# A change to a kernel

A Trainium2 kernel in raw Bass. Each change is traced through the code before it is run; then its result is given, and at the end why.

## The inputs

From the reference program:

~~~python
D_MODEL = 1024
BATCH = 1
SEQ = 128
DEPTH = 1
DEC_BATCH = 1
DEC_SEQ = 512
PAST_LEN = 128
GRID_W = 64
HEAD_DIM = 64
N_Q_HEADS = 8
N_KV_HEADS = 2
GQA_GROUP = N_Q_HEADS // N_KV_HEADS
D_ATTN = N_Q_HEADS * HEAD_DIM
D_KV = N_KV_HEADS * HEAD_DIM
RWKV_HEAD = 64
N_RWKV_HEADS = 8
D_RWKV = N_RWKV_HEADS * RWKV_HEAD
DECAY_LORA = 32
AAA_LORA = 32
GATE_LORA = 96
D_RWKV_IN = 3 * D_RWKV + 2 * DECAY_LORA + 2 * AAA_LORA + GATE_LORA
D_IN = D_ATTN + 2 * D_KV + D_RWKV_IN
D_MIX = D_ATTN + D_RWKV
RWKV_SPLITS = [D_RWKV, 2 * D_RWKV, 3 * D_RWKV, 3 * D_RWKV + 2 * DECAY_LORA, 3 * D_RWKV + 2 * DECAY_LORA + 2 * AAA_LORA]
N_GROUPS = 4
EXPERTS_PER_GROUP = 4
N_EXPERTS = N_GROUPS * EXPERTS_PER_GROUP
TOP_K_FINE = 2
D_EXPERT = 512
Q_BLOCK = 128
ROPE_THETA = 10000.0
NORM_EPS = 1e-6
GN_EPS = 64e-5
DECAY_SCALE = 0.6065306597
kernel_name = 'hymba_gqa_rwkv7_hmoe_diffusion_step'
~~~

The reference program's inputs, by name, type and shape:

~~~text
x_prompt: float32 [1, 128, 1024]
x_sample: float32 [1, 512, 1024]
cache_k: float32 [1, 1, 128, 2, 64]
cache_v: float32 [1, 1, 128, 2, 64]
state_rwkv: float32 [1, 1, 2, 8, 64, 64]
c: float32 [1, 1024]
c_ctx: float32 [1024]
w_mod: float32 [1, 1024, 6144]
b_mod: float32 [1, 6144]
norm1_g: float32 [1, 1024]
norm2_g: float32 [1, 1024]
w_in: float32 [1, 1024, 2528]
mu_shift: float32 [1, 2, 1760]
q_norm_g: float32 [1, 64]
k_norm_g: float32 [1, 64]
w0: float32 [1, 2, 512]
w_lora_up: float32 [1, 2, 32, 512]
a0: float32 [1, 2, 512]
a_lora_up: float32 [1, 2, 32, 512]
g_lora_up: float32 [1, 96, 512]
k_k: float32 [1, 512]
k_a: float32 [1, 512]
r_k: float32 [1, 8, 64]
ln_x_g: float32 [1, 512]
ln_x_b: float32 [1, 512]
w_out: float32 [1, 1024, 1024]
router_c: float32 [1, 1024, 4]
router_c_b: float32 [1, 4]
router_f: float32 [1, 1024, 16]
router_f_b: float32 [1, 16]
exp_gate: float32 [1, 16, 1024, 512]
exp_up: float32 [1, 16, 1024, 512]
exp_down: float32 [1, 16, 512, 1024]
~~~

## The kernel

This version passes the check below. Parts that the changes do not touch are left out, as marked.

~~~python
from contextlib import ExitStack
import numpy as np
import concourse.bass as bass
from concourse import mybir
F32 = mybir.dt.float32
I32 = mybir.dt.int32
ACT = mybir.ActivationFunctionType
ALU = mybir.AluOpType
AX = mybir.AxisListType
P = 128
D = 1024
KT = D // P
T_CTX, T_LAT = 128, 512
T = T_CTX + T_LAT
NTT = T // P
HD = 64
NQ, NKV = 8, 2
D_ATTN = NQ * HD
D_KV = NKV * HD
D_QKV = D_ATTN + 2 * D_KV
PAST = 128
D_RWKV = 512
NC4 = D_RWKV // P
LORA_IN = 128
GATE_LORA = 96
NET = 14
C = 64
NCH = T // C
# ... lines 29 to 32 left out
CAPQ = (4, 3, 5, 2, 2, 4, 2, 2, 4, 3, 3, 3, 3, 4, 2, 2)
# ... lines 34 to 43 left out
_CONST = {}
def _const_cols():
    at = 0
# ... lines 47 to 51 left out
        _CONST[name] = (at, n)
# ... lines 53 to 113 left out
        self.eng, self.sem, self.n = eng, sem, 0
# ... lines 115 to 118 left out
def build(nc, x_prompt, x_sample, cache_k, cache_v, state_rwkv, c, c_ctx, w_mod, b_mod, norm1_g, norm2_g, w_in,
# ... lines 120 to 123 left out
    with ctx:
        phase_sems = []
        def sem(name):
            one = nc.alloc_semaphore(name)
            phase_sems.append(one)
            return one
        top = [0]
        arena = ctx.enter_context(nc.sbuf_tensor("arena", [P, 53000], F32))
        ps = ctx.enter_context(nc.psum_tensor("ps", [P, 8, 512], F32))
        def view(at, *shape):
            n = int(np.prod(shape))
            assert at + n <= 53000, (at, n)
            v = arena[:, at:at + n]
            if len(shape) == 1:
                return v
            names = "abcdef"[:len(shape)]
            return v.rearrange("p (%s) -> p %s" % (" ".join(names), " ".join(names)), **dict(zip(names, shape)))
# ... lines 141 to 156 left out
        rope_c, rope_s = cst("rope_c", 4, HD), cst("rope_s", 4, HD)
# ... lines 158 to 161 left out
        a0v = take(2, NC4)
        kkv, kav, ka1v, rkv, lngv, lnbv = (take(NC4) for _ in range(6))
        gq, gk = take(HD), take(HD)
        LORA_AT = top[0]
        lora_w = take(D_RWKV)
        take(D_RWKV)
        lora_a = take(D_RWKV)
# ... lines 169 to 178 left out
        vcache = take(P)
# ... lines 180 to 183 left out
        CB = top[0]
        rws = view(CB, NET, T)
        qk = view(CB + NET * T, NTT, D_ATTN + D_KV)
        vv = view(CB + NET * T + NTT * (D_ATTN + D_KV), NTT, D_KV)
        R = CB + NET * T + NTT * D_QKV
        attn_d = nc.dram_tensor("attn_scratch", (P, NC4 * T), F32, kind="Internal").ap()
        bonus_d = nc.dram_tensor("bonus_scratch", (P, NC4 * T), F32, kind="Internal").ap()
# ... lines 191 to 194 left out
        at = R
# ... lines 196 to 229 left out
        def chunk_of(what):
# ... lines 231 to 234 left out
            lo, hi = ((0, 512), (512, 768))[j] if kind == "qkv" else (768 + 512 * j, min(768 + 512 * (j + 1), 2528))
# ... lines 236 to 246 left out
        mod_cp, mod2_mm, mod2_cp, red_mm, row_ok, row_tmp = (sem(n) for n in (
# ... lines 248 to 257 left out
        qkv_mm, q_ok, kv_ok, rw_mm, raw_ok, shift_ok = (sem(n) for n in ("qkv_mm", "q_ok", "kv_ok", "rw_mm", "raw_ok", "shift_ok"))
        st_cv, raw_zero = sem("st_cv"), sem("raw_zero")
        dve1, act1, pool1 = sem("dve1"), sem("act1"), sem("pool1")
        at = max(at, MIX_SUMS_END)
# ... lines 262 to 265 left out
        lw_in = view(CB + NET * T + NCH * NC4 * C, T)
        ksq = view(R + NTT * D + 640, NC4, T)
        rk40 = view(LORA_AT + 3 * D_RWKV, P)
        ksq_ok, n_mm, n_ok, nstd_ok, rec_ok, tanh_ok, ones_row = (sem(n) for n in (
            "ksq_ok", "n_mm", "n_ok", "nstd_ok", "rec_ok", "tanh_ok", "ones_row"))
        qT, kT = view(R, 4, T), view(R + 4 * T, T + PAST)
        rot1, rot2 = [htmp.rearrange("p a n -> p (a n)")[:, 640 * i:640 * i + 640] for i in range(2)]
        qn = view(R + NTT * D, NTT, 640)
        sq = qn
        hss, hrs = view(R + NTT * D + 3200, NTT, 10), view(R + NTT * D + 3250, NTT, 10)
        sq_ok, hss_ok, hstd_ok, qn_ok, kc_out, tq_mm, tq_ok = (sem(n) for n in (
            "sq_ok", "hss_ok", "hstd_ok", "qn_ok", "kc_out", "tq_mm", "tq_ok"))
        assert at <= 53000, at
# ... lines 279 to 285 stand in the diff
            (mu[:, 0, 0:13], col(mu_shift[0, 0, 0:13 * P])), (mu[:, 1, 0:13], col(mu_shift[0, 1, 0:13 * P])),
            (mu[0:96, 0, 13:14], mu_shift[0, 0, 13 * P:].rearrange("(p a) -> p a", a=1)),
            (mu[0:96, 1, 13:14], mu_shift[0, 1, 13 * P:].rearrange("(p a) -> p a", a=1)),
        ]
        small = [
            (kkv, col(k_k[0])), (kav, col(k_a[0])), (rkv, col(r_k[0].rearrange("h k -> (h k)"))),
# ... lines 292 to 301 left out
        for z in range(2):
            small += [(a0v[:, z, :], col(a0[0, z]))]
        def decay_logits(pe, tt):
            if tt == 0:
                pe.wait_ge(tanh_ok, 3)
                pe.wait_ge(ones_row, 2)
            if tt >= 2:
                pe.wait_ge(sigw_ok, 2 * tt - 2)
            for z in range(2):
                r_ = slice(64 * z, 64 * z + 33)
                pe.matmul(ps[:, 4 + 2 * (tt % 2) + z, :], lw_in[r_, tt * P:(tt + 1) * P], lora_w[r_, :], start=True, stop=True).then_inc(wl_mm, 1)
# ... lines 313 to 318 stand in the diff
                for tt in range(NTT):
                    src_x = x_prompt[0] if tt == 0 else x_sample[0, (tt - 1) * P:tt * P, :]
                    sp.dma_start(xs[:, tt, :], src_x).then_inc(ld_x[tt], 16)
                for n, (what, slot) in enumerate(order1):
                    src, w = chunk_of(what)
                    if held_by[what]:
# ... lines 325 to 327 left out
                        elif kind == "qkv":
# ... lines 329 to 377 left out
            def _(act):
# ... lines 379 to 402 left out
                def low_out(n):
                    m, e = width_of(E_ORDER[n]), E_ORDER[n]
                    act.wait_ge(rw_mm, n + 1)
                    for cc, (raw_at, t0, bank, w) in enumerate(((1, 0, 2 + n, T_CTX), (130, T_CTX, n, T_LAT))):
                        act.activation(raw[0:m, n, raw_at:raw_at + w], ps[0:m, bank, 0:w], ACT.Identity, bias=low_c[0:m, n, cc:cc + 1])
                        ins = act.activation(rws[0:m, e, t0:t0 + w], ps[0:m, bank, 0:w], ACT.Identity, bias=low_m[0:m, n, cc:cc + 1],
                                             scale=mu_c0[0:m, e:e + 1])
# ... lines 410 to 437 left out
                def qk_turned(tt):
                    act.wait_ge(tq_mm, tt + 1)
                    if tt == 0:
                        act.activation(kT[:, T:T + PAST], ps[:, 6, P:2 * P], ACT.Copy)
                    act.activation(kT[:, tt * P:(tt + 1) * P], ps[:, 6, 0:P], ACT.Copy)
                    act.activation(qT[:, :, tt * P:(tt + 1) * P], ps[:, 7, :].rearrange("p (j t) -> p j t", t=P),
                                   ACT.Copy).then_inc(tq_ok, 1)
# ... lines 445 to 450 stand in the diff
                    act.activation(raw[0:m, u, 1:129], ps[0:m, 2 + u, 0:T_CTX], ACT.Copy)
                    act.activation(raw[0:m, u, 130:642], ps[0:m, u, :], ACT.Copy)
                    act.activation(rws[0:m, e, 0:T_CTX], ps[0:m, 2 + u, 0:T_CTX], ACT.Copy, scale=mu_c0[0:m, e:e + 1])
                    act.activation(rws[0:m, e, T_CTX:], ps[0:m, u, :], ACT.Copy, scale=mu_c0[0:m, e:e + 1]).then_inc(raw_ok, 1)
                    if n - N_LOW < NTT:
                        qk_turned(n - N_LOW)
                    if n in COPY_AT:
                        g = COPY_AT[n]
                        act.wait_ge(mod2_mm, 4 * g + 4)
                        act.activation(modrow[:, g, :], ps[:, 4 + g, :], ACT.Copy).then_inc(mod2_cp, 1)
                    if n == 7:
                        act.wait_ge(qn_ok, NTT)
                        act.wait_ge(shift_ok, 2)
                        act.activation(gate_in[0:GATE_LORA, :], gate_in[0:GATE_LORA, :], ACT.Sigmoid)
                        for z in range(2):
                            act.activation(lw_in[64 * z:64 * z + 32, :], lora_in[32 * z:32 * z + 32, :], ACT.Tanh).then_inc(tanh_ok, 1)
                        act.wait_ge(tanh_ok, 2)
                        act.activation(lora_in[0:64, :], lora_in[64:128, :], ACT.Copy).then_inc(tanh_ok, 1)
                    if n == 10:
                        act.wait_ge(shift_ok, 10)
                        act.wait_ge(tq_mm, NTT)
                        for c4 in range(NC4):
                            act.activation(ksq[:, c4, :], rws[:, 4 + c4, :], ACT.Square, scale=kkv[:, c4:c4 + 1]).then_inc(ksq_ok, 1)
# ... lines 474 to 483 stand in the diff
                def scaled(tt):
                    one = slice(tt, tt + 1)
                    dve.wait_ge(act1, tt + 1)
                    dve.tensor_scalar(ssq[:, one], ssq[:, one], 1.0 / D, EPS, ALU.mult, ALU.add).then_inc(var_ok, 1)
# ... lines 488 to 533 left out
                def mixed(n):
                    e = E_ORDER[n]
                    m = width_of(e)
                    dve.wait_ge(raw_ok, n + 1)
                    r_, o = raw[0:m, n % 2, :], rws[0:m, e, :]
                    for k, off in ((0, 0), (1, 2)):
                        for (a, b), base in (((0, T_CTX), 0), ((T_CTX, T), T_CTX + 1)):
                            ins = dve.scalar_tensor_tensor(o[:, a:b], r_[:, base + off:base + off + b - a],
                                                           mu[0:m, k, e:e + 1], o[:, a:b], ALU.mult, ALU.add)
                            if k == 1 and a:
                                ins.then_inc(shift_ok, 1)
                            else:
                                ch(ins)
# ... lines 547 to 586 left out
                def turned_heads(tt):
                    x = qn[:, tt, :]
                    xh = x.rearrange("p (h d) -> p h d", d=HD)
                    q_out = x[:, 0:512].rearrange("p (j g d) -> p g j d", g=2, d=HD)
                    r1 = rot1.rearrange("p (h d) -> p h d", d=HD)
                    ch(dve.tensor_tensor(r1, qk[:, tt, :].rearrange("p (h d) -> p h d", d=HD),
                                         hrs[:, tt, :].unsqueeze(2).to_broadcast([P, 10, HD]), ALU.mult))
                    if tt == 0:
                        for g in range(2):
                            dve.tensor_tensor(q_out[:, g], r1[:, 4 * g:4 * g + 4], gq.unsqueeze(1).to_broadcast([P, 4, HD]), ALU.mult)
                        dve.tensor_tensor(xh[:, 8:10], r1[:, 8:10], gk.unsqueeze(1).to_broadcast([P, 2, HD]), ALU.mult).then_inc(qn_ok, 1)
                        dve.wait_ge(qn_ok, 1)
                        return
                    dve.tensor_tensor(xh[:, 0:8], r1[:, 0:8], gq.unsqueeze(1).to_broadcast([P, 8, HD]), ALU.mult)
                    ch(dve.tensor_tensor(xh[:, 8:10], r1[:, 8:10], gk.unsqueeze(1).to_broadcast([P, 2, HD]), ALU.mult))
                    cosb = rope_c[:, tt - 1, :].unsqueeze(1).to_broadcast([P, 10, HD])
                    dve.tensor_tensor(r1, xh, cosb, ALU.mult)
                    x4 = x.rearrange("p (h a d) -> p h a d", a=4, d=16)
                    o4 = rot2.rearrange("p (h a d) -> p h a d", a=4, d=16)
                    s4 = rope_s[:, tt - 1, :].rearrange("p (a d) -> p a d", a=4)
                    for k in range(4):
                        ins = dve.tensor_tensor(o4[:, :, k, :], x4[:, :, k ^ 1, :],
                                                s4[:, k, :].unsqueeze(1).to_broadcast([P, 10, 16]), ALU.mult)
                    ch(ins)
                    r2 = rot2.rearrange("p (h d) -> p h d", d=HD)
                    for g in range(2):
                        dve.tensor_tensor(q_out[:, g], r1[:, 4 * g:4 * g + 4], r2[:, 4 * g:4 * g + 4], ALU.add)
                    dve.tensor_tensor(xh[:, 8:10], r1[:, 8:10], r2[:, 8:10], ALU.add).then_inc(qn_ok, 1)
# ... lines 615 to 631 stand in the diff
                        if g == 0:
                            dve.tensor_tensor(row, ps[0:8, 6, :], brow2[0:8, g, :], ALU.add).then_inc(row_ok, 1)
                        else:
                            dve.wait_ge(ld_g2, 32)
                            dve.scalar_tensor_tensor(row, ps[0:8, 6, :], gain_rows[0:8, :], brow2[0:8, g, :], ALU.add, ALU.add).then_inc(row_tmp, 1)
                            dve.wait_ge(row_tmp, 1)
                            dve.tensor_tensor(row, row, g2row[0:8, :], ALU.mult).then_inc(row_ok, 1)
# ... lines 639 to 644 stand in the diff
                    pe.wait_ge(ld_ring[slot_of(what)], landed(what))
                    for k in range(KT):
                        g = k % 4
                        mm = pe.matmul(ps[32 * g:32 * g + 32, bank, :], cond32[:, k, 3 - row:35 - row], ring_of(what)[:, k, :],
# ... lines 649 to 729 left out
                def reduce_rows(g):
                    pe.wait_ge(mod2_cp, g + 1)
                    pe.wait_ge(ld_const2, 16)
                    if g:
                        pe.wait_ge(row_ok, g)
                    else:
                        pe.wait_ge(tq_ok, NTT)
                    pe.matmul(ps[0:8, 6, :], eye32[:, 0:8], modrow[:, g, :], start=True, stop=True).then_inc(red_mm, 1)
                def mod2(J):
                    four_columns(4 + J // 4, ("mod2", J), J % 4, J % 4 == 0, J % 4 == 3).then_inc(mod2_mm, 1)
                def turn_values(tt):
                    if tt >= 2:
                        pe.wait_ge(vt_ok, tt - 1)
# ... lines 743 to 748 stand in the diff
                    pe.wait_ge(ksq_ok, NC4)
                    for tt in range(NTT):
                        for c4 in range(NC4):
                            mm = pe.matmul(ps[32 * c4:32 * c4 + 32, 7, 0:P], nsel[:, 8 - 2 * tt:40 - 2 * tt], ksq[:, c4, tt * P:(tt + 1) * P],
                                           start=(tt == 0), stop=(tt == NTT - 1))
                    mm.then_inc(n_mm, 1)
# ... lines 755 to 767 left out
                for n, e in list(enumerate(E_ORDER))[N_LOW:]:
# ... lines 769 to 771 left out
                    u = n % 2
                    pe.wait_ge(raw_ok, n - 1)
                    for lo, hi, b in ((T_CTX, T, u), (0, T_CTX, 2 + u)):
# ... lines 775 to 892 stand in the diff
                for e in ZERO_LATE:
                    zero_region(sp, e, zrow)
                sp.dma_start(xg_d[SPARE_ROW:, :].rearrange("p (h n) -> p h n", n=512), zrow.unsqueeze(1).to_broadcast([P, 2, 512])).then_inc(z_done, 16)
                sp.dma_start(yg_d[STORED * P:, :].rearrange("(p b) (h n) -> p (b h) n", p=P, n=512),
                             zrow.unsqueeze(1).to_broadcast([P, 4, 512])).then_inc(z_done, 16)
                sp.wait_ge(z_done, 16 * (NE + 2))
            @block.gpsimd
            def _(pool):
                for u in range(2):
                    pool.wait_ge(st_row[u], 32)
                pool.memset(zrow, 0.0).then_inc(z_again, 1)
                pool.wait_ge(kkb_mm, NC4)
                pool.dma_start(mask_s.rearrange("p z a n -> p (z a n)"), consts[:, NCONST:NCONST + 8 * C]).then_inc(ld_mask, 16)
                pool.wait_ge(ld_mask, 16)
            @block.tensor
            def _(pe):
                def bonus_sums(c4):
# ... lines 910 to 922 stand in the diff
                        mm = pe.matmul(ps[:, tt // 4, (tt % 4) * P:(tt % 4 + 1) * P], bsel[32 * c4:32 * c4 + 32, tt],
# ... lines 924 to 943 stand in the diff
                        pe.wait_ge(siga_ok, 2 * NC4)
                    else:
                        pe.wait_ge(exps_ok, 2 * n + p)
                    for i, tt in enumerate(ROUND[p]):
                        mm = pe.matmul(ps[:, 7, i * P:(i + 1) * P], sigT[:, z, tt, c4 * P:(c4 + 1) * P], upto[:, z], start=True, stop=True)
                    mm.then_inc(cs_mm, 1)
                def scores(i):
                    L, j = PAIRS2[i]
# ... lines 952 to 958 stand in the diff
                    for g in range(2):
                        pe.matmul(ps[:, 2 * g + 1, 0:PAST], group(qT, g)[:, j, tok], group(kT, g)[:, T:T + PAST],
                                  start=True, stop=True).then_inc(s_mm, 1)
                def ctx_scores(g):
                    if g == 0:
                        pe.wait_ge(exps_ok, 4 * NC4)
                    else:
                        pe.wait_ge(cexp_ok, 4)
                    for j in range(4):
                        mm = pe.matmul(ps[:, 7, j * P:(j + 1) * P], group(qT, g)[:, j, 0:P], group(kT, g)[:, 0:P], start=True, stop=True)
                    mm.then_inc(xs_mm, 1)
                def turn(i, g):
                    n = 2 * i + g
                    pe.wait_ge(exp_ok, n + 1)
                    if n:
                        pe.wait_ge(pt_ok, n)
                    else:
                        pe.wait_ge(siga_ok, 2 * NC4)
# ... lines 977 to 979 left out
                    if k >= 0:
                        pe.wait_ge(inv_ok, k + 1)
                        for y in range(2):
                            mm = pe.matmul(ps[64 * y:64 * y + 64, 5, P:2 * P], rinv[:, 2 * k + y:2 * k + y + 1].to_broadcast([P, HD]), ident,
                                           start=True, stop=True)
                    mm.then_inc(pt_mm, 1)
                def values(i):
                    L, j = PAIRS2[i]
                    pe.wait_ge(pt_ok, 2 * i + 2)
                    if i:
                        pe.wait_ge(ev_ok, i)
                    for y in range(5):
                        for g in range(2):
# ... lines 993 to 1009 stand in the diff
                for i in range(NP2):
                    turn(i, 0)
                    if i + 1 < NP2:
                        scores(i + 1)
                    turn(i, 1)
                    if i == NP2 - 1:
                        pe.wait_ge(ops_done, 2 * NC4)
                        pe.wait_ge(exp_ok, 2 * NP2)
                        for n in range(4):
                            diag_blocks(pe, n, (n - n % 2, n - n % 2 + 1), n % 2).then_inc(first_mm, 1)
                    if i < NP2 - 2:
# ... lines 1021 to 1025 left out
                pe.wait_ge(cnorm_ok, 1)
                pe.wait_ge(pt_ok, 2 * NP2)
# ... lines 1028 to 1030 left out
                mm.then_inc(ct_mm, 1)
                values(NP2 - 1)
                pe.wait_ge(ct_ok, 1)
                for g in range(2):
                    mm = pe.matmul(ps[64 * g:64 * g + 64, 7, :], vv[:, 0, HD * g:HD * g + HD], probT_c[:, g].rearrange("p j t -> p (j t)"),
                                   start=True, stop=True)
                mm.then_inc(cpv_mm, 1)
            @block.scalar
            def _(act):
                def decays(k):
                    act.wait_ge(wl_mm, k + 1)
                    act.activation(sigT[:, k % 2, k // 2, :], ps[:, 4 + k % 4, :], ACT.Sigmoid).then_inc(sigw_ok, 1)
                def rates(c4):
# ... lines 1044 to 1050 stand in the diff
                        act.activation(part(z, K_, c4), part(z, B_, c4), ACT.Identity, bias=ka1v[:, c4:c4 + 1],
                                       scale=kav[:, c4:c4 + 1]).then_inc(kf_ok, 1)
                def exps(n, p):
                    c4, z = n // 2, 1 - n % 2
                    act.wait_ge(cs_mm, 2 * n + p + 1)
                    if n >= 2 and p == 0:
                        act.wait_ge(ops_done, n - 1)
                    last = C - 1 if z == 0 else 0
                    lo, hi = 2 * ROUND[p][0], 2 * ROUND[p][-1] + 2
                    sums = ps[:, 7, 0:(hi - lo) * C].rearrange("p (c t) -> p c t", t=C)
                    act.activation(part(z, R_, c4)[:, lo:hi], sums, ACT.Exp, scale=-DS)
                    act.activation(pc_all[:, z, c4, lo:hi], sums[:, :, last], ACT.Exp, scale=-DS)
                    act.activation(by_chunk(t_ei[n % 2])[:, lo:hi], sums, ACT.Exp, scale=DS).then_inc(exps_ok, 1)
                def ctx_exps(g):
                    act.wait_ge(cmax_ok, g + 1)
                    for j in range(4):
                        m = 32 + 4 * g + j
                        act.activation(prob_c[:, g, j], ps[:, 7, j * P:(j + 1) * P], ACT.Exp, bias=negmax[:, m:m + 1],
                                       accum_out=rsum[:, m:m + 1]).then_inc(cexp_ok, 1)
# ... lines 1070 to 1097 left out
                for i in range(NP2):
# ... lines 1099 to 1110 left out
                    if i in (5, 9, 13):
                        act.wait_ge(ev_ok, i - 1)
                        attn_store(i // 4, i // 4 - 1)
                for n in range(0, 4, 2):
                    act.wait_ge(first_mm, n + 2)
                    diag_out(act, Mx, slice(n, n + 2), n).then_inc(first_out, 1)
                ctx_exps(1)
                act.wait_ge(ct_mm, 1)
                act.activation(probT_c.rearrange("p g j t -> p g (j t)"), ps[:, 4:6, :], ACT.Copy).then_inc(ct_ok, 1)
                act.wait_ge(ev_ok, NP2)
                attn_store(NLAT, NLAT - 1)
                act.wait_ge(cpv_mm, 1)
                act.wait_ge(st_aT[0], 32)
                act.activation(attnT[0], ps[:, 7, :].rearrange("p (j t) -> p j t", t=P), ACT.Copy).then_inc(at_ok, 1)
                act.wait_ge(at_ok, 1)
                attn_store(0, NLAT)
                act.wait_ge(st_bo, 16)
                act.wait_ge(st_aT[0], 32)
                act.wait_ge(st_aT[1], 16)
# ... lines 1130 to 1139 stand in the diff
                    dve.wait_ge(bo_mm, c4 + 1)
# ... lines 1141 to 1146 stand in the diff
                    c4, z = n // 2, 1 - n % 2
                    kk, ei = part(0, A_, c4), by_chunk(t_ei[n % 2])
                    R__, B__, K__, A__ = (part(z, i, c4) for i in (R_, B_, K_, A_))
                    if k == 0:
                        dve.wait_ge(siga_ok, 2 * c4 + 2)
                        dve.wait_ge(kf_ok, 2 * c4 + 2)
                        dve.tensor_tensor(B__, B__, kk, ALU.mult).then_inc(bk_ok, 1)
                    elif k == 1:
                        dve.tensor_tensor(K__, K__, by_chunk(rws[:, 4 + c4, :]), ALU.mult).then_inc(bk_ok, 1)
                    elif k == 2:
                        dve.wait_ge(exps_ok, 2 * n + 2)
                        dve.wait_ge(bk_ok, 2 * n + 1)
                        if n:
                            dve.wait_ge(ops_done, n)
                        k3, e3, a3 = kk, R__, A__
                        if z:
                            dve.tensor_copy(a3[:, :, C - 1:C], k3[:, :, C - 1:C])
                            dve.tensor_tensor(a3[:, :, 0:C - 1], k3[:, :, 0:C - 1], e3[:, :, 1:C], ALU.mult).then_inc(a_ok, 1)
# ... lines 1165 to 1171 left out
                    else:
                        dve.wait_ge(a_ok, n + 1)
                        dve.tensor_tensor(R__, R__, by_chunk(rws[:, c4, :]), ALU.mult).then_inc(ops_done, 1)
                def maximum(i, g):
                    n = 2 * i + g
                    dve.wait_ge(s_mm, n + 1)
                    dve.tensor_reduce(negmax[:, n:n + 1], score_banks(g), AX.X, ALU.max, negate=True).then_inc(max_ok, 1)
                def ctx_maximum(g):
                    dve.wait_ge(xs_mm, g + 1)
                    dve.tensor_reduce(negmax[:, 32 + 4 * g:36 + 4 * g], ps[:, 7, :].rearrange("p (j t) -> p j t", t=P), AX.X, ALU.max,
                                      negate=True).then_inc(cmax_ok, 1)
                def inverted(i):
                    dve.wait_ge(exp_ok, 2 * i + 2)
                    dve.reciprocal(rinv[:, 2 * i:2 * i + 2], rsum[:, 2 * i:2 * i + 2]).then_inc(inv_ok, 1)
                def divided(i):
                    L, j = PAIRS2[i]
                    if j == 0 and L >= 2:
                        dve.wait_ge(st_aT[L % 2], 16 * (L // 2))
# ... lines 1190 to 1201 stand in the diff
                maximum(0, 1)
                for i in range(NP2):
                    product(i // 2, 3 * (i % 2))
                    inverted(i)
                    if i >= 2:
                        divided(i - 2)
                    if i + 1 < NP2:
# ... lines 1209 to 1214 left out
                dve.wait_ge(ops_done, 2 * NC4)
# ... lines 1216 to 1218 left out
                dve.wait_ge(first_out, 2)
# ... lines 1220 to 1316 left out
        with nc.Block() as block:
            @block.sync
            def _(sp):
                assert steps_until(1, 0, 2) <= 2 and steps_until(0, 0, 4) <= 4
                assert steps_until(1, 7, NCH) <= 6 and steps_until(1, 4, 7) <= 8
                for s in range(2, STEPS):
# ... lines 1323 to 1326 left out
                    for k, done in enumerate((d1_mm, l5_mm, d2_mm)):
# ... lines 1328 to 1336 left out
                        else:
# ... lines 1338 to 1340 left out
                            to, src, got = (bonus2, bonus_d, ld_bo) if s < 8 else (attnX, attn_d, ld_at)
# ... lines 1342 to 1371 left out
            def _(pe):
# ... lines 1373 to 1383 left out
                def inner(s):
# ... lines 1385 to 1388 left out
                    for p in range(2):
                        for j in range(NC4):
                            h = p * NC4 + j
                            for z in range(2):
                                X = (T1 if z == 0 else T2)[g % 2]
# ... lines 1394 to 1704 left out
        for n in range(NE):
            at, to = sum(CAPQ[:n]), sum(CAPQ[:n + 1])
            FIRST_ROUND.append(at // 4)
            LAST_ROUND.append((to - 1) // 4)
            for r in range(at // 4, (to - 1) // 4 + 1):
                lo, hi = max(at, 4 * r), min(to, 4 * r + 4)
# ... lines 1711 to 1730 left out
        prod = small_view(NTT, NE)
# ... lines 1732 to 2653 left out
~~~

## The check

Each version is built for the chip and then run in the instruction-level simulator with its race detector on. The run must end, and the outputs must be finite and agree with the reference within bounds. A version can fail by a data race, a semaphore race, a deadlock, NaN or inf, wrong values, a read of memory that it has not written, or a refusal by the build. The simulator fills memory that was never written with NaN and refuses most reads of bytes that still belong to an earlier tile.

## Change 1, to the kernel above

~~~diff
--- before.py
+++ after.py
@@ -279,7 +279,8 @@
         vt = view(CB + NET * T, NTT, 2, NC4, C)
         vt_mm, vt_ok, wl_mm = sem("vt_mm"), sem("vt_ok"), sem("wl_mm")
         COPY_AT = {9: 0, 12: 1}
-        ROW_AT = {10: 0, 13: 1}
+        ROW_AHEAD = {11: 0, 13: 1}
+        VALUES_BESIDE = {3: (0, 1), 5: (2, 3), 7: (4,)}
         def col(v):
             return v.rearrange("(t p) -> p t", p=P)
         small_mu = [
@@ -313,6 +314,106 @@
         N_LOW = 2
         def width_of(e):
             return P if e < NET - 1 else GATE_LORA
+        CHM = R + 4 * T + T + PAST
+        chm = view(CHM, 2, NCH, NC4, 4, C)
+        at = CHM + 8 * NC4 * T
+        sigT = view(at, 2, NTT, D_RWKV)
+        prob_c, probT_c = view(at, 2, 4, P), view(at + 8 * P, 2, 4, P); at += 2 * NTT * D_RWKV
+        probT = view(at, 2, 2, 6, P); at += 2 * 2 * 6 * P
+        t_ei = [view(at, T), lw_in]; at += T
+        t_rk = [t_ei[0], probT.rearrange("p a g y t -> p (a g y t)")[:, 0:T]]
+        negmax, rsum, rinv = view(at, 40), view(at + 40, 40), view(at + 80, 40); at += 120
+        zrow = view(53000 - 512, 512)
+        assert at <= 53000 - 512, at
+        attnT = [view(_CONST["rope_c"][0], 4, P), rws[:, 12, 0:4 * P].rearrange("p (j t) -> p j t", t=P)]
+        prob = view(LORA_AT, 2, 640)
+        A_, R_, B_, K_ = range(4)
+        def side_of(z, j):
+            return z ^ (j % 2)
+        def place_of(z, k, j):
+            return 5 - k if side_of(z, j) and k >= B_ else k
+        z_again = sem("zrow_set")
+        (rk_ok, bo_mm, bo_ok, kkb_mm, kk_ok, sigw_ok,
+         al_mm, siga_ok, kf_ok, cs_mm, exps_ok, bk_ok, a_ok, ops_done, st_bo) = (sem(n) for n in (
+             "rk_ok", "bo_mm", "bo_ok", "kkb_mm", "kk_ok", "sigw_ok", "al_mm", "siga_ok", "kf_ok", "cs_mm", "exps_ok", "bk_ok", "a_ok", "ops_done", "st_bo"))
+        (xs_mm, cmax_ok, cexp_ok, cnorm_ok, ct_mm, ct_ok, cpv_mm, s_mm, max_ok, exp_ok, inv_ok, pt_mm, pt_ok, pv_mm, ev_ok, at_ok,
+         dve2) = (sem(n) for n in (
+             "ctx_s_mm", "ctx_max_ok", "ctx_exp_ok", "ctx_norm_ok", "ctx_turn_mm", "ctx_turn_ok", "ctx_pv_mm", "s_mm", "max_ok",
+             "exp_ok", "inv_ok", "pt_mm", "pt_ok", "pv_mm", "ev_ok", "at_ok", "dve2"))
+        st_aT, st_last = [sem("st_attn0"), sem("st_attn1")], nc.alloc_semaphore("st_attn_last")
+        NLAT = NTT - 1
+        PAIRS2 = [(L, j) for L in range(NLAT) for j in range(4)]
+        NP2 = len(PAIRS2)
+        def group(v, g):
+            return v[64 * g:64 * g + 64]
+        def value_tile(y, g):
+            return vv[:, 1 + y, HD * g:HD * g + HD] if y < 4 else vcache[:, HD * g:HD * g + HD]
+        def score_banks(g):
+            return ps[:, 2 * g:2 * g + 2, :].rearrange("p b n -> p (b n)")[:, 0:640]
+        def two_banks(b, m=P):
+            return ps[0:m, b:b + 2, 0:T // 2]
+        def rate_bank(z):
+            return 4 + 2 * z
+        def whole(b, n=T):
+            return ps[:, b:b + 2, :].rearrange("p b n -> p (b n)")[:, 0:n]
+        def divisors_with(i, g):
+            return NP2 - 1 if (i, g) == (NP2 - 1, 1) else i - 1 if g == 0 else -1
+        def divisors(i):
+            return probT[:, (i + 1) % 2, 0, 5] if i + 1 < NP2 else probT[:, i % 2, 1, 5]
+        def halves(v):
+            return v.rearrange("p (b n) -> p b n", b=2)
+        def by_chunk(v):
+            return v.rearrange("p (c t) -> p c t", t=C)
+        def part(z, k, c4):
+            return chm[:, z, :, c4, place_of(z, k, c4), :]
+        N_CTX = T_CTX // C
+        STEPS = NCH
+        NHEAD = 2 * NC4
+        def chunk_at(z, s):
+            f, n = (0, N_CTX) if s < N_CTX else (N_CTX, NCH - N_CTX)
+            i = s - f
+            return f + i if z == 0 else f + n - 1 - i
+        def rows(v, p):
+            return v[64 * p:64 * p + 64]
+        def kinds(k, z, s, j, p):
+            return rows(chm, p)[:, z, chunk_at(z, s), j, place_of(z, k, j), :]
+        def diagonal(v):
+            return v.rearrange("p (b x) -> p b x", b=2)[:, :, 0:512].rearrange("p b (i j) -> p b i j", i=16)[:, :, :, 0:16]
+        def diag_blocks(pe, s, banks, e):
+            for z in range(2):
+                still, moved = (A_, B_) if z == 0 else (B_, A_)
+                for j in range(NC4):
+                    at_c = e * 128 + j * 32
+                    for b in range(2):
+                        for p in range(2):
+                            q = 64 * side_of(z, j) + 32 * b
+                            mm = pe.matmul(ps[q:q + 32, banks[p], at_c:at_c + 32],
+                                           kinds(still, z, s, j, p)[:, 32 * b:32 * b + 32],
+                                           kinds(moved, z, s, j, p)[:, 32 * b:32 * b + 32], start=True, stop=True)
+            return mm
+        def diag_out(act, to, banks, e0):
+            return act.activation(to.rearrange("q c (p m) -> q p m c", p=2)[:, :, 4 * e0:4 * e0 + 8, :],
+                                  ps[:, banks, 0:256].rearrange("q p (m c) -> q p m c", m=8), ACT.Copy, scale=-1.0)
+        def solve(dve, ch, lo, hi):
+            O = diagonal(Of)
+            for i in range(lo, hi):
+                pr = prod[:, :, 0:i, 0:i]
+                column = Msf.rearrange("p (b x) -> p b x", b=2)[:, :, i:32 * i:32]
+                ch(dve.tensor_tensor(pr, column.unsqueeze(2).to_broadcast([P, 2, i, i]),
+                                     O[:, :, 0:i, 0:i].rearrange("p b j c -> p b c j"), ALU.mult))
+                ch(dve.tensor_reduce(O[:, :, i, 0:i], pr, AX.X, ALU.add))
+        MX0, MS0, OF0, PROD0 = (CB + n for n in (0, 1024, 2080, 3136))
+        SOLVE_END = CB + 3648
+        assert SOLVE_END <= CB + 8 * T
+        Mx, Msf, Of, prod = view(MX0, 32, 32), view(MS0, 2 * 528), view(OF0, 2 * 528), view(PROD0, 2, 16, 16)
+        EARLY = 13
+        first_mm, first_out, ld_mask = sem("first_diag_mm"), sem("first_diag_ok"), sem("ld_mask")
+        ROUND = ((0, 1, 2), (3, 4))
+        PV = 6
+        def weighted_keys(dve, c4):
+            if c4 >= 2:
+                dve.wait_ge(bo_mm, c4 - 1)
+            dve.scalar_tensor_tensor(t_rk[c4 % 2], rws[:, c4, :], rkv[:, c4:c4 + 1], rws[:, 4 + c4, :], ALU.mult, ALU.mult).then_inc(rk_ok, 1)
         with nc.Block() as block:
             @block.sync
             def _(sp):
@@ -445,6 +546,11 @@
                 act.wait_ge(ld_small, 16 * (len(small) + 8))
                 for n, e in list(enumerate(E_ORDER))[N_LOW:]:
                     m = P
+                    if n == NET - 1:
+                        for tt in range(NTT):
+                            act.wait_ge(vt_mm, tt + 1)
+                            act.activation(vt[:, tt].rearrange("q p j n -> q j p n"), ps[:, 2 * (tt % 2), :].rearrange("q (j p n) -> q j p n", j=NC4, p=2),
+                                           ACT.Copy).then_inc(vt_ok, 1)
                     u = n % 2
                     act.wait_ge(rw_mm, n + 1)
                     act.wait_ge(shift_ok, n - 1)
@@ -474,10 +580,6 @@
                     if n == 12:
                         act.wait_ge(n_ok, 1)
                         act.activation(rk40, rk40, ACT.Sqrt).then_inc(nstd_ok, 1)
-                for tt in range(NTT):
-                    act.wait_ge(vt_mm, tt + 1)
-                    act.activation(vt[:, tt].rearrange("q p j n -> q j p n"), ps[:, 2 * (tt % 2), :].rearrange("q (j p n) -> q j p n", j=NC4, p=2),
-                                   ACT.Copy).then_inc(vt_ok, 1)
             @block.vector
             def _(dve):
                 ch = Chain(dve, dve1)
@@ -615,17 +717,8 @@
                     dve.wait_ge(qn_ok, tt + 1)
                 turned_heads(0)
                 for n in range(N_LOW, NET):
-                    mixed(n)
-                    if n - N_LOW + 1 < NTT:
-                        turned_heads(n - N_LOW + 1)
-                    if n == NTT + 1:
-                        for z in range(2):
-                            dve.memset(lw_in[64 * z + 32:64 * z + 33, :], 1.0).then_inc(ones_row, 1)
-                    if n == 11:
-                        dve.wait_ge(n_mm, 1)
-                        dve.tensor_scalar(rk40, ps[:, 7, 0:P], 1e-12, None, ALU.add).then_inc(n_ok, 1)
-                    if n in ROW_AT:
-                        g = ROW_AT[n]
+                    if n in ROW_AHEAD:
+                        g = ROW_AHEAD[n]
                         row = mrow2[0:8, g, :]
                         dve.wait_ge(red_mm, g + 1)
                         dve.wait_ge(ld_brow[g], 32)
@@ -639,6 +732,16 @@
                     if n == 13:
                         dve.wait_ge(nstd_ok, 1)
                         dve.reciprocal(rk40, rk40).then_inc(rec_ok, 1)
+                        weighted_keys(dve, 0)
+                    mixed(n)
+                    if n - N_LOW + 1 < NTT:
+                        turned_heads(n - N_LOW + 1)
+                    if n == NTT + 1:
+                        for z in range(2):
+                            dve.memset(lw_in[64 * z + 32:64 * z + 33, :], 1.0).then_inc(ones_row, 1)
+                    if n == 11:
+                        dve.wait_ge(n_mm, 1)
+                        dve.tensor_scalar(rk40, ps[:, 7, 0:P], 1e-12, None, ALU.add).then_inc(n_ok, 1)
             @block.tensor
             def _(pe):
                 def four_columns(bank, what, row=0, first=True, last=True):
@@ -743,6 +846,13 @@
                     for j in range(NC4):
                         mm = pe.transpose(ps[:, 2 * (tt % 2), j * P:(j + 1) * P], rws[:, 8 + j, tt * P:(tt + 1) * P], ident)
                     mm.then_inc(vt_mm, 1)
+                def beside_last(k):
+                    if k == 3:
+                        reduce_rows(1)
+                        pe.wait_ge(raw_ok, NET - 1)
+                        pe.wait_ge(shift_ok, 10)
+                    for tt in VALUES_BESIDE.get(k, ()):
+                        turn_values(tt)
                 def norms():
                     pe.wait_ge(ld_const2, 16)
                     pe.wait_ge(tq_ok, NTT)
@@ -775,118 +885,17 @@
                         for k in range(KT):
                             mm = pe.matmul(ps[:, b, 0:hi - lo], ring_of(what)[:, k, (e % 4) * P:(e % 4) * P + P],
                                            hT[:, k, lo:hi], start=(k == 0), stop=(k == KT - 1))
+                            if n == NET - 1 and lo:
+                                beside_last(k)
                     mm.then_inc(rw_mm, 1)
                     if n - N_LOW < NTT:
                         turn_heads(n - N_LOW)
                     if n == 11:
                         norms()
-                    if n in ROW_AT:
-                        reduce_rows(ROW_AT[n])
+                    if n == 10:
+                        reduce_rows(0)
                     for J in MOD2_AT.get(n, ()):
                         mod2(J)
-                pe.wait_ge(raw_ok, 13)
-                pe.wait_ge(shift_ok, 10)
-                for tt in range(NTT):
-                    turn_values(tt)
-                pe.wait_ge(mod2_cp, 2)
-                decay_logits(pe, 0)
-        CHM = R + 4 * T + T + PAST
-        chm = view(CHM, 2, NCH, NC4, 4, C)
-        at = CHM + 8 * NC4 * T
-        sigT = view(at, 2, NTT, D_RWKV)
-        prob_c, probT_c = view(at, 2, 4, P), view(at + 8 * P, 2, 4, P); at += 2 * NTT * D_RWKV
-        probT = view(at, 2, 2, 6, P); at += 2 * 2 * 6 * P
-        t_ei = [view(at, T), lw_in]; at += T
-        t_rk = [t_ei[0], probT.rearrange("p a g y t -> p (a g y t)")[:, 0:T]]
-        negmax, rsum, rinv = view(at, 40), view(at + 40, 40), view(at + 80, 40); at += 120
-        zrow = view(53000 - 512, 512)
-        assert at <= 53000 - 512, at
-        attnT = [view(_CONST["rope_c"][0], 4, P), rws[:, 12, 0:4 * P].rearrange("p (j t) -> p j t", t=P)]
-        prob = view(LORA_AT, 2, 640)
-        A_, R_, B_, K_ = range(4)
-        def side_of(z, j):
-            return z ^ (j % 2)
-        def place_of(z, k, j):
-            return 5 - k if side_of(z, j) and k >= B_ else k
-        z_again = sem("zrow_set")
-        (rk_ok, bo_mm, bo_ok, kkb_mm, kk_ok, sigw_ok,
-         al_mm, siga_ok, kf_ok, cs_mm, exps_ok, bk_ok, a_ok, ops_done, st_bo) = (sem(n) for n in (
-             "rk_ok", "bo_mm", "bo_ok", "kkb_mm", "kk_ok", "sigw_ok", "al_mm", "siga_ok", "kf_ok", "cs_mm", "exps_ok", "bk_ok", "a_ok", "ops_done", "st_bo"))
-        (xs_mm, cmax_ok, cexp_ok, cnorm_ok, ct_mm, ct_ok, cpv_mm, s_mm, max_ok, exp_ok, inv_ok, pt_mm, pt_ok, pv_mm, ev_ok, at_ok,
-         dve2) = (sem(n) for n in (
-             "ctx_s_mm", "ctx_max_ok", "ctx_exp_ok", "ctx_norm_ok", "ctx_turn_mm", "ctx_turn_ok", "ctx_pv_mm", "s_mm", "max_ok",
-             "exp_ok", "inv_ok", "pt_mm", "pt_ok", "pv_mm", "ev_ok", "at_ok", "dve2"))
-        st_aT, st_last = [sem("st_attn0"), sem("st_attn1")], nc.alloc_semaphore("st_attn_last")
-        NLAT = NTT - 1
-        PAIRS2 = [(L, j) for L in range(NLAT) for j in range(4)]
-        NP2 = len(PAIRS2)
-        def group(v, g):
-            return v[64 * g:64 * g + 64]
-        def value_tile(y, g):
-            return vv[:, 1 + y, HD * g:HD * g + HD] if y < 4 else vcache[:, HD * g:HD * g + HD]
-        def score_banks(g):
-            return ps[:, 2 * g:2 * g + 2, :].rearrange("p b n -> p (b n)")[:, 0:640]
-        def two_banks(b, m=P):
-            return ps[0:m, b:b + 2, 0:T // 2]
-        def rate_bank(c4, z):
-            return 4 * (c4 % 2) + 2 * z
-        def whole(b, n=T):
-            return ps[:, b:b + 2, :].rearrange("p b n -> p (b n)")[:, 0:n]
-        def divisors_with(i, g):
-            return NP2 - 1 if (i, g) == (NP2 - 1, 1) else i - 1 if g == 0 else -1
-        def divisors(i):
-            return probT[:, (i + 1) % 2, 0, 5] if i + 1 < NP2 else probT[:, i % 2, 1, 5]
-        def halves(v):
-            return v.rearrange("p (b n) -> p b n", b=2)
-        def by_chunk(v):
-            return v.rearrange("p (c t) -> p c t", t=C)
-        def part(z, k, c4):
-            return chm[:, z, :, c4, place_of(z, k, c4), :]
-        N_CTX = T_CTX // C
-        STEPS = NCH
-        NHEAD = 2 * NC4
-        def chunk_at(z, s):
-            f, n = (0, N_CTX) if s < N_CTX else (N_CTX, NCH - N_CTX)
-            i = s - f
-            return f + i if z == 0 else f + n - 1 - i
-        def rows(v, p):
-            return v[64 * p:64 * p + 64]
-        def kinds(k, z, s, j, p):
-            return rows(chm, p)[:, z, chunk_at(z, s), j, place_of(z, k, j), :]
-        def diagonal(v):
-            return v.rearrange("p (b x) -> p b x", b=2)[:, :, 0:512].rearrange("p b (i j) -> p b i j", i=16)[:, :, :, 0:16]
-        def diag_blocks(pe, s, banks, e):
-            for z in range(2):
-                still, moved = (A_, B_) if z == 0 else (B_, A_)
-                for j in range(NC4):
-                    at_c = e * 128 + j * 32
-                    for b in range(2):
-                        for p in range(2):
-                            q = 64 * side_of(z, j) + 32 * b
-                            mm = pe.matmul(ps[q:q + 32, banks[p], at_c:at_c + 32],
-                                           kinds(still, z, s, j, p)[:, 32 * b:32 * b + 32],
-                                           kinds(moved, z, s, j, p)[:, 32 * b:32 * b + 32], start=True, stop=True)
-            return mm
-        def diag_out(act, to, banks, e0):
-            return act.activation(to.rearrange("q c (p m) -> q p m c", p=2)[:, :, 4 * e0:4 * e0 + 8, :],
-                                  ps[:, banks, 0:256].rearrange("q p (m c) -> q p m c", m=8), ACT.Copy, scale=-1.0)
-        def solve(dve, ch, lo, hi):
-            O = diagonal(Of)
-            for i in range(lo, hi):
-                pr = prod[:, :, 0:i, 0:i]
-                column = Msf.rearrange("p (b x) -> p b x", b=2)[:, :, i:32 * i:32]
-                ch(dve.tensor_tensor(pr, column.unsqueeze(2).to_broadcast([P, 2, i, i]),
-                                     O[:, :, 0:i, 0:i].rearrange("p b j c -> p b c j"), ALU.mult))
-                ch(dve.tensor_reduce(O[:, :, i, 0:i], pr, AX.X, ALU.add))
-        MX0, MS0, OF0, PROD0 = (CB + n for n in (0, 1024, 2080, 3136))
-        SOLVE_END = CB + 3648
-        assert SOLVE_END <= CB + 8 * T
-        Mx, Msf, Of, prod = view(MX0, 32, 32), view(MS0, 2 * 528), view(OF0, 2 * 528), view(PROD0, 2, 16, 16)
-        EARLY = 13
-        first_mm, first_out, ld_mask = sem("first_diag_mm"), sem("first_diag_ok"), sem("ld_mask")
-        ROUND = ((0, 1, 2), (3, 4))
-        PV = 6
-        with nc.Block() as block:
             @block.sync
             def _(sp):
                 sp.wait_ge(z_again, 1)
@@ -910,13 +919,15 @@
                     pe.wait_ge(rk_ok, c4 + 1)
                     if c4:
                         pe.wait_ge(bo_ok, c4)
+                    else:
+                        pe.wait_ge(raw_ok, NET)
+                        pe.wait_ge(vt_ok, NTT)
                     for hf in range(2):
                         mm = pe.matmul(ps[:, 2 + hf, 0:T // 2], blockones, t_rk[c4 % 2][:, hf * T // 2:(hf + 1) * T // 2], start=True, stop=True)
                     mm.then_inc(bo_mm, 1)
                 def spread_norm(c4):
                     if c4 == 0:
                         pe.wait_ge(rec_ok, 1)
-                        pe.wait_ge(vt_ok, NTT)
                     else:
                         pe.wait_ge(kk_ok, c4)
                     for tt in range(NTT):
@@ -924,20 +935,16 @@
                                        rk40[32 * c4:32 * c4 + 32, :], start=True, stop=True)
                     mm.then_inc(kkb_mm, 1)
                 def rate_logits(c4):
-                    if c4 == 0:
-                        pe.wait_ge(kk_ok, NC4)
-                        pe.wait_ge(bo_ok, NC4)
-                    elif c4 == 1:
-                        pe.wait_ge(sigw_ok, 2 * NTT)
-                    else:
-                        pe.wait_ge(siga_ok, 2 * c4 - 2)
-                    for hf in range(2):
-                        for z in range(2):
+                    for z in range(2):
+                        if c4:
+                            pe.wait_ge(siga_ok, 2 * c4 - 1 + z)
+                        else:
+                            pe.wait_ge(sigw_ok, 2 * NTT)
+                        for hf in range(2):
                             r_ = slice(64 * hf + 32 * z, 64 * hf + 32 * z + 32)
-                            mm = pe.matmul(ps[:, rate_bank(c4, z) + hf, 0:T // 2], lora_a[r_, c4 * P:(c4 + 1) * P],
+                            mm = pe.matmul(ps[:, rate_bank(z) + hf, 0:T // 2], lora_a[r_, c4 * P:(c4 + 1) * P],
                                            lora_in[r_, hf * T // 2:(hf + 1) * T // 2], start=True, stop=True)
-                            if hf == 1:
-                                mm.then_inc(al_mm, 1)
+                        mm.then_inc(al_mm, 1)
                 def running_sums(n, p):
                     c4, z = n // 2, 1 - n % 2
                     if n + p == 0:
@@ -952,7 +959,8 @@
                     if i:
                         pe.wait_ge(exp_ok, 2 * i)
                     else:
-                        pe.wait_ge(siga_ok, 2 * NC4 - 2)
+                        pe.wait_ge(kk_ok, NC4)
+                        pe.wait_ge(bo_ok, NC4)
                     tok = slice((L + 1) * P, (L + 2) * P)
                     for g in range(2):
                         pe.matmul(ps[:, 2 * g, :], group(qT, g)[:, j, tok], group(kT, g)[:, P:T], start=True, stop=True)
@@ -993,17 +1001,26 @@
                             mm = pe.matmul(ps[64 * g:64 * g + 64, PV, j * P:(j + 1) * P], value_tile(y, g),
                                            probT[:, i % 2, g, y], start=(y == 0), stop=(y == 4))
                     mm.then_inc(pv_mm, 1)
+                pe.wait_ge(mod2_cp, 2)
+                decay_logits(pe, 0)
+                pe.wait_ge(row_ok, 2)
+                pe.wait_ge(n_ok, 1)
                 decay_logits(pe, 1)
                 bonus_sums(0)
                 spread_norm(0)
-                for c4 in range(1, NC4):
-                    if c4 > 1:
-                        decay_logits(pe, c4)
-                    bonus_sums(c4)
-                    spread_norm(c4)
+                decay_logits(pe, 2)
+                bonus_sums(1)
+                decay_logits(pe, 3)
+                spread_norm(1)
                 decay_logits(pe, 4)
-                for c4 in range(NC4):
-                    rate_logits(c4)
+                bonus_sums(2)
+                rate_logits(0)
+                spread_norm(2)
+                rate_logits(1)
+                bonus_sums(3)
+                rate_logits(2)
+                spread_norm(3)
+                rate_logits(3)
                 scores(0)
                 running_sums(0, 0)
                 running_sums(0, 1)
@@ -1044,7 +1061,7 @@
                     for z in range(2):
                         act.wait_ge(al_mm, 2 * c4 + z + 1)
                         act.activation(part(z, B_, c4).rearrange("p (b c) t -> p b c t", b=2),
-                                       two_banks(rate_bank(c4, z)).rearrange("p b (c t) -> p b c t", t=C), ACT.Sigmoid, bias=a0v[:, z, c4:c4 + 1]).then_inc(siga_ok, 1)
+                                       two_banks(rate_bank(z)).rearrange("p b (c t) -> p b c t", t=C), ACT.Sigmoid, bias=a0v[:, z, c4:c4 + 1]).then_inc(siga_ok, 1)
                 def key_factors(c4):
                     act.wait_ge(siga_ok, 2 * c4 + 2)
                     for z in range(2):
@@ -1130,10 +1147,6 @@
             @block.vector
             def _(dve):
                 ch = Chain(dve, dve2)
-                def weighted_keys(c4):
-                    if c4 >= 2:
-                        dve.wait_ge(bo_mm, c4 - 1)
-                    dve.scalar_tensor_tensor(t_rk[c4 % 2], rws[:, c4, :], rkv[:, c4:c4 + 1], rws[:, 4 + c4, :], ALU.mult, ALU.mult).then_inc(rk_ok, 1)
                 def bonus(c4):
                     if c4 == 0:
                         dve.wait_ge(vt_mm, NTT)
@@ -1141,6 +1154,8 @@
                     v_ = halves(rws[:, 8 + c4, :])
                     dve.tensor_tensor(v_, two_banks(2), v_, ALU.mult).then_inc(bo_ok, 1)
                 def unit_keys(c4):
+                    if c4 == 0:
+                        dve.wait_ge(kc_out, 16)
                     dve.wait_ge(kkb_mm, c4 + 1)
                     dve.scalar_tensor_tensor(part(0, A_, c4), by_chunk(rws[:, 4 + c4, :]), kkv[:, c4:c4 + 1], by_chunk(whole(0)), ALU.mult, ALU.mult).then_inc(kk_ok, 1)
                 def product(n, k):
@@ -1190,12 +1205,12 @@
                     dve.wait_ge(pv_mm, i + 1)
                     dve.wait_ge(pt_ok, min(2 * i + 3, 2 * NP2))
                     dve.tensor_tensor(attnT[L % 2][:, j], ps[:, PV, j * P:(j + 1) * P], divisors(i), ALU.mult).then_inc(ev_ok, 1)
-                weighted_keys(0)
-                weighted_keys(1)
+                dve.wait_ge(shift_ok, NET)
+                weighted_keys(dve, 1)
                 for c4 in range(NC4):
                     bonus(c4)
                     if c4 + 2 < NC4:
-                        weighted_keys(c4 + 2)
+                        weighted_keys(dve, c4 + 2)
                     unit_keys(c4)
                 dve.wait_ge(kk_ok, NC4)
                 maximum(0, 0)
~~~

### Trace

1. Hunks in order.
 - Constants: `ROW_AT` becomes `ROW_AHEAD = {11: 0, 13: 1}`, and `VALUES_BESIDE` is new.
 - The second phase's views, semaphores and helpers move ahead of the first block. `rate_bank` loses `c4`, and `weighted_keys` becomes shared.
 - ACT: the `vt` copies move to the head of trip n=13.
 - DVE: the row work, reciprocal and `weighted_keys(dve, 0)` move ahead of `mixed(n)`.
 - PE: `beside_last(k)` puts `reduce_rows(1)` and the value transposes inside trip 13. The second `with nc.Block()` goes, so the block barrier goes too.
 - PE, second part: `bonus_sums`, `rate_logits` and `scores` get new waits, `spread_norm` loses its `vt_ok` wait, and the issue order is new.
 - ACT uses `rate_bank(z)`. DVE gains `kc_out` and `shift_ok` waits.

2. PE trip 13. u=1, so the passes use bank 1 (lo=128) and bank 3 (lo=0). `if n == NET - 1 and lo` fires only in the first pass, while bank 1 is accumulating. The inserted work writes bank 6 (reduction) and banks 0 and 2 (transposes). Do the inserted start flags disturb the sum in bank 1? The Trainium skill's PSUM page says a clear covers only the bank holding the output, so bank 1 is untouched.

3. Are banks 0 and 2 free? Trip 12 (u=0) used them, and `pe.wait_ge(raw_ok, NET - 1)` is 13, which ACT raises after reading both in trip 12. Tile 2 reuses bank 0 after `vt_ok` 1, tile 3 reuses bank 2 after 2, and tile 4 reuses bank 0 after 3. Each count matches the copy that empties the bank.

4. Does ACT at n=13 block against PE? ACT waits `vt_mm` 1 to 5 before `rw_mm` 14. PE posts 1 and 2 at k=3, 3 and 4 at k=5, and 5 at k=7. PE's only inner waits are on `vt_ok`, which ACT raises in the same sequence. No cycle.

5. `reduce_rows(1)` waits `mod2_cp` 2 and `row_ok` 1. The copy for g=1 is in ACT trip 12 and needs `mod2_mm` 8. The old code issued `reduce_rows(1)` ahead of trip 13's `mod2` calls and finished, so all eight precede trip 13. `row_ok` 1 comes from DVE at the head of n=11, which needs `red_mm` 1 from PE after trip 10. DVE at n=13 needs `red_mm` 2 (k=3 of PE's trip) and `nstd_ok` 1 (ACT trip 12). ACT trip 12 needs `n_ok`, from the end of DVE trip 11. Every edge here points backward in trip number, or from PE to ACT or DVE within one trip, as at PE's k=3.

6. `weighted_keys(dve, 0)` reads `rws[:, 0]` and `rws[:, 4]` on DVE, where program order alone does not make read-after-write safe. Which semaphore covers them? DVE has passed `raw_ok` 13. ACT's trip 12 waited `shift_ok` 11 before that, so `mixed(0)` to `mixed(10)` are covered. The Square on blocks 4-7 and the transposes on 8-11 both rely on `shift_ok` 10, and the two low blocks come first, so those ten fill trips 0-9. Block 0 is thus in trips 10-13, and it is trip 10 if the order ascends. `E_ORDER` itself is left out. Block 1 is read only after `dve.wait_ge(shift_ok, NET)`.

7. `t_rk[0]` lies at R+32000 to R+32640 (3328+20480+5120+3072). It is written while PE still reads the ring and `hT` in trip 13. The first phase's layout beyond R is in left-out lines, so whether this range is live cannot be settled. The printed views there (`qT`, `kT`, `qn`, `ksq`, `hss`, `hrs`) end by R+8420, clear of it.

8. Without the barrier, what guards the other new writes? `sigT` is written by ACT after its trip 13, so after `rw_mm` 14, when PE's ring and `hT` reads are finished. DVE may still be in `mixed(13)` reading `raw`; the address of `raw` is left out. `t_rk[1]` and `chm` are written by DVE after `shift_ok` 14, which follows `raw_ok` 14 and hence `rw_mm` 14. `chm` starts at R+3328 and covers `qn` row 0 at R+5120. A store signalling `kc_out` plausibly reads that row, and `dve.wait_ge(kc_out, 16)` precedes the first `unit_keys`. `ksq` was consumed by the norms, before `n_mm`.

9. PSUM at the joint. `decay_logits(0)` takes banks 4 and 5 after `mod2_cp` 2, so both have been copied out into `modrow`. `decay_logits(1)` takes 6 and 7 after `row_ok` 2 (bank 6 read) and `n_ok` 1 (bank 7 read). `bonus_sums(0)` takes 2 and 3 after `raw_ok` 14 and `vt_ok` 5. `spread_norm(0)` follows on the same queue and takes 0 and 1, under the same two waits. The `vt_ok` wait removed from `spread_norm` is therefore still in force.

10. `rate_logits` now uses only banks 4-7. c4=0 waits `sigw_ok` 10, so all decay banks are read. For c4=1, z=0 waits `siga_ok` 1 and z=1 waits 2; for c4=3 the counts are 5 and 6. ACT posts 2·c4+z+1, so each wait names the reader of that bank pair. `al_mm` still rises once per z, in ACT's order. The two `hf` row tiles write different banks, so row tiles never share one. `scores(0)` takes banks 0-3 after `kk_ok` 4 and `bo_ok` 4, the last readers. `running_sums` and `turn` keep `siga_ok` 8.

11. The new PE order: d0, d1, b0, s0, d2, b1, d3, s1, d4, b2, r0, s2, r1, b3, r2, s3, r3. DVE runs key 1, bonus 0, key 2, unit 0, bonus 1, key 3, unit 1, bonus 2, unit 2, bonus 3, unit 3. b1 needs `bo_ok` 1, s1 `kk_ok` 1, b2 `rk_ok` 3 and `bo_ok` 2, b3 `rk_ok` 4 and `bo_ok` 3: each is already reachable. `t_rk[0]` is rewritten by key 2 after `bo_mm` 1. One opening remains: if ACT waited `bo_ok` 4 between decays and rates, b3 behind r1 would hang. That ACT body is left out, and the printed lines show no such wait.

12. Later reuse: `prob` overlays `lora_w` and `lora_a`. It is filled by ACT after the maxima, hence after `s_mm`. The scores follow `rate_logits(3)` on PE, whose matmuls complete in program order. `bonus` overwrites values in place after `vt_mm` 5. The pool's memset of `zrow` still waits on `st_row`; what the first phase kept there is not printed.

13. Weighing. Every printed wait, bank and count closes. The riskiest new access is the reuse of banks across the vanished barrier, closed by `pe.wait_ge(raw_ok, NET)`, `vt_ok`, `row_ok` and `n_ok`. What is left is overlap in the unprinted layout (`t_rk[0]`, `raw`, `zrow`), which would be a data race, and a possible hang in the unprinted ACT order. The forecast is a pass, with a race as the main alternative.

Verdict before the run: it passes the check (chance of passing: 66 in 100).

### Result

The version passed the check. It also gave the right result on a Trainium2 chip.

## Why change 1 passed

A near version failed with a data race:

~~~text
RaceCondition: Single-core race (core 0)
WRITE(arena) without proper synchronization with prior op READ(arena) that updates kc_out to 16, but this WRITE only waited on kc_out >= 0. The prior op is SDMA packets on HWDGE queue of SP (qSPDynamicHW) engines 0,1,2,3,4,5,6,7,8,9,10,11,12,13,14,15 (#36 on engine 0).
Prior Instruction I-105 :  SP DMACopy out=[dt.float32@out_2_dram_set:[[128, 128], [1, 128]]] in=[dt.float32@arena_set+24689:[[53000, 128], [1, 128]]] queue=qSPDynamicHW mode=Copy oob_is_err=True cce_op=AluOpType.bypass single_packet=False ant_dge_precooked=True  update:S[kc_out]+=16
[cut]
~~~

From that version to this one:

~~~diff
--- before.py
+++ after.py
@@ -1155,4 +1155,6 @@
                     dve.tensor_tensor(v_, two_banks(2), v_, ALU.mult).then_inc(bo_ok, 1)
                 def unit_keys(c4):
+                    if c4 == 0:
+                        dve.wait_ge(kc_out, 16)
                     dve.wait_ge(kkb_mm, c4 + 1)
                     dve.scalar_tensor_tensor(part(0, A_, c4), by_chunk(rws[:, 4 + c4, :]), kkv[:, c4:c4 + 1], by_chunk(whole(0)), ALU.mult, ALU.mult).then_inc(kk_ok, 1)
~~~

The riskiest point is the reuse of `qn` memory once the second `with nc.Block() as block:` is gone. Row 0 of `qn` starts at R+5120, so its key columns 512 to 639 start at R+5632. The near version's message names a DMA that reads 128 columns at arena+24689 and raises `kc_out` to 16. If that is R+5632, R is 19057.

`chm` starts at R+3328. The store's source then begins at offset 2304, which is 2·1024+256: chunk 2, `c4` 1, place 0. That is where `part(0, A_, 1)` is written, so the racing write is likely `unit_keys(1)`; the cut message does not name it.

The versions differ only by `dve.wait_ge(kc_out, 16)` at the head of `unit_keys`. Without it the write "only waited on kc_out >= 0". Placed at `c4 == 0`, it precedes all four writes on the same queue. Later `exps` writes follow `kk_ok` 4 through `scores(0)`, so they inherit it.

The rule comes from the message: an engine's write over a DMA's source must be ordered after that DMA's completion. The Trainium skill agrees that only the full 16 shows completion. In the earlier kernel the block boundary likely gave this order together with an explicit wait on `kc_out`, which is not printed.

The trace in hindsight. Step 8 decided it: it found `chm` lying over `qn` row 0 and closed that with the `kc_out` wait before the first `unit_keys`. One sentence of step 4 is false: `vt_ok` is not PE's only inner wait, because `beside_last(3)` also waits for `mod2_cp` 2, `ld_const2` 16, `row_ok` 1, `raw_ok` 13 and `shift_ok` 10. None of these needs ACT's trip 13, so its "No cycle" stands. Step 13 named the reuse of banks as the riskiest access, but the near version failed on arena memory. Step 8's "plausibly reads that row" was a guess, since the store is left out; the message's 128-column source, at what fits R+5632, supports it.

Step 6 leaned on the left-out `E_ORDER`, steps 7, 8 and 12 on unprinted layout (`t_rk[0]`, `raw`, `zrow`), and step 11 on the unprinted ACT order. The simulator pass settles these doubts for the checked run: no race and no hang. The chip run adds only that its result was right.

To carry over. When a block boundary between two phases is removed, list every DMA still reading the old phase's memory and check that each engine's first new write over its source is ordered after that DMA's completion.
